# A change to a kernel

A Trainium2 kernel in Tile. Each change is traced through the code before it is run; then its result is given, and at the end why.

## The inputs

From the reference program:

~~~python
D_MODEL = 2048
BATCH = 1
SEQ = 512
DEPTH = 1
MEM_LEN = 256
EPS = 1e-6
NEG = -1e30
BIG = 1e30
NSA_HEADS = 8
NSA_KV_HEADS = 2
NSA_GROUP = NSA_HEADS // NSA_KV_HEADS
NSA_DK = 128
NSA_DV = 128
CMP_LEN = 32
CMP_STRIDE = 16
CMP_HIDDEN = 256
SEL_BLOCK = 64
SEL_TOP = 16
WINDOW = 512
NSA_QBLOCK = 64
GLA_HEADS = 4
GLA_DK = 128
GLA_DV = 256
GLA_GATE_RANK = 16
GLA_GATE_NORM = 16.0
GLA_CHUNK = 64
D_MIX = NSA_HEADS * NSA_DV + GLA_HEADS * GLA_DV
MEM_HEADS = 4
MEM_DH = 128
D_FF = -(-8 * D_MODEL // (3 * 256)) * 256
IN_SIZES = (
    NSA_HEADS * NSA_DK,
    NSA_KV_HEADS * NSA_DK, NSA_KV_HEADS * NSA_DV,
    NSA_KV_HEADS * NSA_DK, NSA_KV_HEADS * NSA_DV,
    NSA_KV_HEADS * NSA_DK, NSA_KV_HEADS * NSA_DV,
    3 * NSA_HEADS,
    GLA_HEADS * GLA_DK, GLA_HEADS * GLA_DK,
    GLA_HEADS * GLA_DV,
    GLA_GATE_RANK,
    GLA_HEADS * GLA_DV,
)
D_IN = sum(IN_SIZES)
kernel_name = 'hymba_nsa_gla_alibi_memory_block'
~~~

The reference program's inputs, by name, type and shape:

~~~text
x: float32 [1, 512, 2048]
mem: float32 [1, 256, 2048]
g_mix: float32 [1, 2048]
w_in: float32 [1, 2048, 5672]
b_nsa_gate: float32 [1, 24]
g_q: float32 [1, 128]
g_kc: float32 [1, 128]
g_ks: float32 [1, 128]
g_kw: float32 [1, 128]
pe_k: float32 [1, 32, 128]
pe_v: float32 [1, 32, 128]
w_ck1: float32 [1, 4096, 256]
w_ck2: float32 [1, 256, 128]
w_cv1: float32 [1, 4096, 256]
w_cv2: float32 [1, 256, 128]
g_nsa_out: float32 [1, 128]
w_gk2: float32 [1, 16, 512]
b_gk: float32 [1, 512]
g_gla_out: float32 [1, 256]
w_out: float32 [1, 2048, 2048]
g_cross: float32 [1, 2048]
g_mem: float32 [1, 2048]
w_cq: float32 [1, 2048, 512]
w_ck: float32 [1, 2048, 512]
w_cv: float32 [1, 2048, 512]
g_cq: float32 [1, 128]
g_ck: float32 [1, 128]
w_co: float32 [1, 512, 2048]
g_ffn: float32 [1, 2048]
w_gu: float32 [1, 2048, 11264]
w_down: float32 [1, 5632, 2048]
~~~

## The kernel

This version passes the check below. Parts that the changes do not touch are left out, as marked.

~~~python
import math
from contextlib import ExitStack
import numpy as np
import concourse.bass as bass
import concourse.tile as tile
from concourse import mybir
from concourse._compat import with_exitstack
F32 = mybir.dt.float32
F32R = mybir.dt.float32r
U32 = mybir.dt.uint32
AF = mybir.ActivationFunctionType
OP = mybir.AluOpType
AX = mybir.AxisListType
T = 512
D = 2048
KT = D // 128
MEM = 256
NT = T // 128
D_FF = 5632
NF = D_FF // 128
KP = KT // 2
NB = D_FF // 512
AHEAD = 150
EVICT = 170
NK = NF // 2
NH = 8
GH = 4
GATE_NORM = 16.0
EPS = 1e-6
HEAD_SCALE = 128.0 ** -0.5
LEVELS = (64, 32, 16, 8, 4, 2, 1)
UM = {s: 128 + 128 * n for n, s in enumerate(LEVELS)}
POFF = (0, 128, 384, 768)
PTB = 1
MIX_ORDER = (0, 1, 4, 5, 2, 3, 8, 9, 10, 11, 12, 6, 13, 14, 15, 7)
IN_ORDER = (1, 2, 8, 3, 9, 4, 10, 5, 11, 6, 12, 7, 13)
TOFF = (0, 512, 896, 1152)
W_SUM, W_NORM, W_LEVEL = 3, 2, 2
LAG = 3
SUMS = ((80, 190, 16), (222, 268, 4), (298, 311, 2), (323, 388, 10))
LATE_SUMS = 12
SV = {}
# ... lines 43 to 48 left out
NSV = _n
@with_exitstack
def hybrid_block(ctx: ExitStack, tc: tile.TileContext, x_t, mem_t, sv, cmat, umask, w_a, w_r67, w_v, w_vg, w_v3,
                 w_vsw, w_gk2, w_c1, w_c2, w_out, w_cq, w_ck, w_cv, w_co, w_gu, w_down, y_t):
    nc = tc.nc
    V, S, G, PE = nc.vector, nc.scalar, nc.gpsimd, nc.tensor
    const = ctx.enter_context(tc.tile_pool(name="const", bufs=1))
    held = ExitStack()
    pool_b = held.enter_context(tc.tile_pool(name="sbb", bufs=1))
    first = ExitStack()
    pool = first.enter_context(tc.tile_pool(name="sba", bufs=1, side="right"))
    LATE = {"X", "P", "PH", "PL", "Q", "n", "e", "st", "ss", "sm", "mn", "cf"}
    dram = ctx.enter_context(tc.tile_pool(name="dram", bufs=8, space=bass.MemoryType.DRAM))
    psp = ctx.enter_context(tc.tile_pool(name="ps", bufs=1, space=bass.MemoryType.PSUM))
    def sb(shape, tag, bufs, dt=F32):
        return (pool_b if tag in LATE else pool).tile(shape, dt, name=tag, tag=tag, bufs=bufs)
    def small(tag, bufs):
        return sb([128, 32], tag, bufs)
    def triple(tag):
        return small(tag, 2)[:, :3 * NT].rearrange("p (a i) -> p a i", i=NT)
    for tag, n, bufs in (("wh", 1024, 3), ("wl", 1024, 3), ("w", 1024, 2)):
        sb([128, n], tag, bufs, F32 if tag == "w" else F32R)
    def bank(tag):
        return psp.tile([128, 512], F32, name=tag, tag=tag, bufs={"mm": 3, "s": 2, "t": 2, "o": 1}[tag])
    BUFS = {"X": 32, "KV": 12, "M": 4, "Q": 4, "st": 4, "e": 2, "q1": 2, "n": 3, "on": 3, "rs": 1, "ss": 1}
    def row(tag, dt=F32):
        return sb([128, 512], tag, BUFS[tag], dt)
    last_mm = [None]
    def mm(*args, **kw):
        last_mm[0] = PE.matmul(*args, **kw)
    class Flows:
        def __init__(self):
            self.now, self.live, self.marks = 0, [], []
        def start(self, gen):
            f = [0, gen]
            self.live.append(f)
            self.step(f)
        def step(self, f):
            try:
                f[0] = self.now + next(f[1])
            except StopIteration:
                self.live.remove(f)
        def tick(self):
            self.now += 1
            while self.marks and self.marks[0][0] <= self.now:
                self.marks.pop(0)[1]()
            for f in list(self.live):
                if f[0] <= self.now:
                    self.step(f)
        def until(self, ready):
            while not ready():
                self.tick()
        def drain(self):
            self.until(lambda: not self.live)
    flows = Flows()
    td = [dram.tile([128, 2048], F32, name="td", tag="td", bufs=NK) for kp in range(NK)]
    def add_quarters(j, accumulate):
        dst = [td[i % NK][:, 1024 * (i // NK):1024 * (i // NK) + 1024] for i in (j, j - NK)]
        def go():
            if accumulate:
                i = G.dma_start(dst[0], dst[1] if j >= NK else w_down[1, j], accum_op=OP.add, max_dma_last_dim=2048)
            else:
                i = G.dma_start(dst[0], w_down[0 if j >= NK else 3, j % NK])
            tc.add_manual_dep(i.ins, last_mm[0].ins.name,
                              mybir.DependencyInfo(mybir.DependencyClass.Sync, mybir.DependencyReason.DATA),
                              reason="in its turn")
        return go
# ... lines 116 to 118 left out
    def split(hi, lo, src, gain=None):
        if gain is None:
            return S.copy(hi, src), V.tensor_sub(lo, src, hi)
        return (S.activation(hi, src, AF.Copy, scale=gain),
                V.scalar_tensor_tensor(lo, src, gain, hi, op0=OP.mult, op1=OP.subtract))
    last_cast = [None]
    def split_row(src, gain=None, tag="X"):
        pair = row(tag, F32R), row(tag, F32R)
        last_cast[0] = split(*pair, src, gain)[0]
        return pair
    class Weights:
        def __init__(self, src, cols, cut=1024, ahead=400, raws=(), step=1024):
            self.src, self.cols, self.cut, self.step, self.raws, self.parts = src, cols, cut, step, raws, []
            self.done = False
            if ahead:
                with tc.high_priority(offset=ahead):
                    while len(self.parts) * cut < cols:
                        self.load()
# ... lines 137 to 149 left out
        def __call__(self, a, n):
            if a // self.cut == len(self.parts):
                self.load()
            hi, lo = self.parts[a // self.cut]
            c = a % self.cut
            return hi[:, c:c + n], lo[:, c:c + n]
    def mm3(ps, lhs, rhs, start, stop, again=False):
        mm(ps, lhs[0], rhs[0], start=start, stop=False, skip_group_check=again)
        mm(ps, lhs[0], rhs[1], start=False, stop=False, skip_group_check=again)
        mm(ps, lhs[1], rhs[0], start=False, stop=stop, skip_group_check=again)
    def part(pair, a, n):
        return pair[0][:, a:a + n], pair[1][:, a:a + n]
    held_vecs = const.tile([128, 192], F32, name="vecs")
    vecs = held_vecs[:, :NSV]
    ident = const.tile([128, 128], F32, name="ident")
    cm = pool.tile([128, 640], F32, name="cm")
    nc.sync.dma_start(vecs, sv)
    S.preload_act_table_set("natural_log_exp_and_others")
    ones_r = pool.tile([128, 128], F32R, name="ones_r")
    dist, cdist = cm[:, 0:512], cm[:, 512:640]
    def vec(name, i=0, p=slice(0, 128)):
        a = SV[name][0] + i
        return vecs[p, a:a + 1]
    eps, one = vec("eps"), vec("one")
    ones = pool.tile([128, 64], F32, name="ones")
# ... lines 175 to 185 left out
    def inv_rms(dst, src, n, tmp):
        S.activation(dst, src, AF.Ln, bias=eps, scale=1.0 / n)
        S.activation(dst, dst, AF.Exp, scale=-0.5)
        S.activation(tmp, dst, AF.Square)
        V.scalar_tensor_tensor(tmp, src, n * EPS, tmp, op0=OP.add, op1=OP.mult)
        V.tensor_scalar(tmp, tmp, -0.5 / n, 1.5, op0=OP.mult, op1=OP.add)
        V.tensor_mul(dst, dst, tmp)
    def column_sums(sq, cols=T, tag="n", ps="s", wait=1, ahead=0):
        hi, lo = row(tag, F32R)[:, :cols], row(tag, F32R)[:, :cols]
        with tc.high_priority(offset=ahead):
            split(hi, lo, sq)
        yield wait
        ps = bank(ps)[:, :cols]
        mm(ps, ones_r, hi, start=True, stop=False)
        mm(ps, ones_r, lo, start=False, stop=True)
        return ps
    def token_norm(ss, n, cols=T):
        rs = row("rs")[:, :cols]
        ps = yield from column_sums(ss, cols, ahead=200)
        inv_rms(rs, ps, n, row("n")[:, :cols])
        return rs
    def token_norm_col(ss, n, tiles, more=None):
        ps = bank("s")
        for i in range(tiles):
            mm(ps[:, i:i + 1], ss[:, 128 * i:128 * i + 128], one, start=True, stop=more is None)
            if more is not None:
                mm(ps[:, i:i + 1], more[:, 128 * i:128 * i + 128], one, start=False, stop=True)
        rc = const.tile([128, 8], F32, name="rc", tag="rc", bufs=4)[:, :tiles]
        inv_rms(rc, ps[:, :tiles], n, const.tile([128, 32], F32, name="rt", tag="rt", bufs=1)[:, :tiles])
        return rc
# ... lines 216 to 221 left out
        sq = row("n")[:, :cols]
# ... lines 223 to 231 left out
    def wide(dt=F32):
        return sb([128, 544], "KS", 4, dt)
    def project(w, src, cols=T, m=128):
        ps = bank("mm")
        for kt in range(len(src)):
            mm3(ps[:m, :cols], w(m * kt, m), src[kt], start=kt == 0, stop=kt == len(src) - 1)
            if kt % (2 * T // cols) == 1:
                flows.tick()
        return ps[:m, :cols]
    def natural(src, lhs, cols, n, before=None, after=None, tags=("mm", "mm", "o", "mm"), fine=False):
        acc = [bank(tags[i]) for i in range(n)]
        for kq in range(4):
# ... lines 244 to 258 left out
    def natural_end(acc, a, b, r, dst):
        out = []
        for i, t in enumerate(acc):
            d = dst(i)
            out.append(d)
            if isinstance(d, tuple):
                split(*d, t[:, a:b], r[:, i:i + 1])
            else:
                S.activation(d, t[:, a:b], AF.Copy, scale=r[:, i:i + 1])
        return out
    def spill(t):
        d = dram.tile([128, 512], F32, name="spill")
        G.dma_start(d, t)
        return d
    xg = []
    ss = row("ss")
    first_x = []
    def load_x(kt):
        xr = row("st")
        with tc.high_priority(offset=0 if kt < 4 else 40 if kt < 8 else 100):
# ... lines 279 to 286 left out
        sq = row("n")
        with tc.high_priority(offset=200 if kt == KT - 1 else -20 if kt < 4 else 0):
            S.activation(sq, xr, AF.Square)
            V.tensor_add(ss, ss, sq)
    def x_ahead(kq):
        while kq and len(xg) < min(4 * kq + 4, KT):
            load_x(len(xg))
        if kq == 3:
            flows.start(x_norm())
    def x_lhs(kt, i):
        if kt == len(xg):
            load_x(kt)
        return part(xg[kt], 128 * i, 128)
    norm = {}
    def x_norm():
        norm["row"] = yield from token_norm(ss, D)
        norm["col"] = token_norm_col(ss, D, NT)
# ... lines 304 to 309 left out
    rc2 = small("rc2", 1)[:, :NT]
# ... lines 311 to 317 left out
    gates = pool.tile([128, NT, 24], F32, name="gates")
    def in_tile(n):
        return project(Weights(w_a[n], 2048), xg)
# ... lines 321 to 332 left out
        S.activation(gates, gates, AF.Exp, scale=-1.0)
        V.tensor_scalar(gates, gates, 1.0, None, op0=OP.add)
# ... lines 335 to 351 left out
    fold = pool.tile([128, 64], F32, name="fold")
# ... lines 353 to 355 left out
    def steps(t, *dims):
        return type(t)(t.tensor, t.offset, [t.ap[0], *dims])
    def block(j):
        a = 128 * (j // 2) if j % 2 else 256 + 128 * (j // 2)
        return slice(a, a + 128)
# ... lines 361 to 366 left out
        S.activation(t1, pz, AF.Abs, bias=b)
        S.activation(t1, t1, AF.Exp, scale=-1.0)
        S.activation(t1, t1, AF.Ln, bias=one)
        la = row("q1")
        V.tensor_scalar(la, pz, b, 0.0, op0=OP.add, op1=OP.min)
# ... lines 372 to 382 left out
        at = sb([128, 1280], "P", 2)
        G.memset(at[:, :512], 0.0)
        diag = at[:, :512].rearrange("p (j i) -> p j i", i=128)
        def place(s, ps):
            if s == 0:
                m = um[0][:, 0:128][:, None, :].to_broadcast([128, NT, 128])
                V.copy_predicated(diag, m, ps.rearrange("p (j i) -> p j i", i=128))
                return
            c = UM[s]
            k = 64 // s
            m = um[c // 512][:, c % 512:c % 512 + 128].rearrange("p (u n s) -> p u n s", u=2, s=s)
            V.copy_predicated(steps(at, (256 + s, 2), (128, 2), (2 * s, k), (1, s)),
                              m[:, :, None].to_broadcast([128, 2, 2, k, s]),
                              steps(ps, (s, 2), (128, 2), (2 * s, k), (1, s)))
# ... lines 397 to 402 left out
        def level(s, ex):
            def v(t):
                return t.rearrange("p (n t s) -> p n t s", t=2, s=s)
            V.tensor_mul(v(ex)[:, :, 0], v(k)[:, :, 0], v(ex)[:, :, 0])
            if s == 256:
                for a, b in ((256, 384), (384, 256)):
                    V.tensor_mul(ex[:, a:a + 128], q[:, b:b + 128], ex[:, a:a + 128])
            else:
                V.tensor_mul(v(ex)[:, :, 1], v(q)[:, :, 0 if s == 128 else 1], v(ex)[:, :, 1])
            return ex
# ... lines 413 to 461 left out
        before = None
# ... lines 463 to 489 left out
        sq, s1 = row("on"), row("on")
# ... lines 491 to 527 left out
    def compress_unit(acc, which, lu, halves):
        w = Weights(w_c1[which, lu], 2048)
        for l in range(8):
            c = 128 * (l % 4)
            hi, lo = w(256 * l, 256)
            both = (acc[:, :256], halves[l // 4][:, c:c + 128], hi)
            high = (acc[:64, :256], halves[l // 4][:, c:c + 64], lo)
            first, last = lu == 0 and l == 0, lu == 3 and l == 7
            for i, m in enumerate((both, high) if first else (high, both)):
                mm(*m, start=first and i == 0, stop=last and i == 1)
            if l % 4 == 3:
                flows.tick()
# ... lines 540 to 546 left out
        S.activation(h1, pre, AF.Exp, scale=-1.0)
        V.tensor_scalar(h1, h1, 1.0, None, op0=OP.add)
# ... lines 549 to 558 left out
    def short_rows(n):
        us = []
        for kv in range(2):
            ps = in_tile(n + kv)
            u = row("KV")
            V.tensor_mul(u, ps, rs)
            us.append(u)
        return us
# ... lines 567 to 569 left out
    vc = pool.tile([96, 256], F32R, name="vc")
    done = set()
    def finish(gen, name):
        yield from gen
        done.add(name)
# ... lines 575 to 612 left out
    def nsa_head(h, ps):
# ... lines 614 to 617 left out
        sq = row("n")
# ... lines 619 to 629 left out
        V.tensor_scalar(sl, sl, slope, None, op0=OP.mult)
# ... lines 631 to 637 left out
        def coefficients(b):
            V.reciprocal(cf[:, b, :], sm[:, b, :])
            V.tensor_mul(cf[:, b, :], cf[:, b, :], gates[:, :, 3 * h + b])
        pc, pc3 = sb([128, NT, 32], "pc", 1), sb([128, NT, 3, 32], "pc3", 1)
        def visible(i, s):
            V.scalar_tensor_tensor(pc[:, i], cdist[:, 32 * i:32 * i + 32], sl[:, i:i + 1], s, op0=OP.mult, op1=OP.add)
        def weigh_blocks():
            V.tensor_reduce(mn[:, 0, :], pc, axis=AX.X, op=OP.min)
            V.tensor_sub(pc, mn[:, 0, :][:, :, None].to_broadcast([128, NT, 32]), pc)
            V.tensor_mul(pc, pc, sc[:, :, None].to_broadcast([128, NT, 32]))
            S.activation(pc, pc, AF.Exp)
            V.reduce_sum(sm[:, 0, :], pc, axis=AX.X)
            coefficients(0)
            V.tensor_mul(pc3, pc[:, :, None, :].to_broadcast([128, NT, 3, 32]),
                         cf[:, 0, :][:, :, None, None].to_broadcast([128, NT, 3, 32]))
        ps_ = []
        def scale(b):
            coefficients(1 + b)
            for i in range(NT):
                n = 128 * (i + 1)
                pi = ps_[b][:, POFF[i]:POFF[i] + n]
                V.tensor_scalar(pi, pi, cf[:, 1 + b, i:i + 1], None, op0=OP.mult)
# ... lines 660 to 694 left out
        for b in range(2):
            pt = sb([128, 1280], "PH", PTB, F32R), sb([128, 1280], "PL", PTB, F32R)
            def turn(j):
                n = 128 * (NT - j)
                tp = bank("t")
                for i in range(j, NT):
                    PE.transpose(tp[:, 128 * (i - j):128 * (i - j) + 128],
                                 ps_[b][:, POFF[i] + 128 * j:POFF[i] + 128 * j + 128], ident)
                split(*part(pt, TOFF[j], n), tp[:, :n])
            def weigh(j):
                n = 128 * (NT - j)
                mm3(o[:, 128 * j:], part(vsw[j], 256 * b + 128 * kv, 128), part(pt, TOFF[j], n),
                    start=False, stop=b == 1 and j == NT - 1)
# ... lines 708 to 720 left out
        sq = row("on")
# ... lines 722 to 735 left out
    def swish_gate(m, ps):
        t = row("st")
        G.dma_start(t, mix[8 + m])
        r1, e = row("q1"), row("st")
        V.tensor_mul(r1, ps, rs)
        S.activation(e, r1, AF.Exp, scale=-1.0)
        S.activation(e, e, AF.Ln, bias=one)
        S.activation(e, e, AF.Exp, scale=-1.0)
        V.tensor_mul(r1, r1, e)
        V.tensor_mul(t, t, r1)
        mix[8 + m] = spill(t) if m < 6 else t
# ... lines 747 to 772 left out
    ss = row("ss")
    x1g, x1d = [], []
    mem = {"k": [], "v": []}
    def load_mem(kt, hi, lo, raw, squares):
        t = row(raw)
        (nc.sync if squares else G).dma_start(t, mem_t[:, MEM * kt:MEM * kt + 512])
# ... lines 779 to 785 left out
        sq = row("n" if kt else "rs")
        S.activation(sq, t, AF.Square)
        if kt:
            V.tensor_add(mem["ss"], mem["ss"], sq)
# ... lines 790 to 808 left out
    def mem_norm():
        s = mem["ss"][:, :MEM]
        V.tensor_add(s, s, mem["ss"][:, MEM:])
        yield 1
        mem["col"] = token_norm_col(s, D, 2)
# ... lines 814 to 817 left out
        ss, f, tmp = [small(t, 2)[:, :8] for t in ("sm", "mn", "cf")]
# ... lines 819 to 843 left out
    def project_keys():
        flows.start(mem_norm())
        acc_k = [bank("t"), bank("t")]
        for kq in range(4):
            w = Weights(w_ck[kq], 2048)
            for k in range(4):
                kt = 4 * kq + k
                for i in range(2):
                    mm3(acc_k[i], part(mem["k"][kt], 128 * i, 128), w(512 * k, 512), start=kt == 0, stop=kt == KT - 1)
                flows.tick()
        flows.start(mem_keys(acc_k))
# ... lines 855 to 862 left out
    for m in range(KT):
        ps = begun[m] if m < 2 else project(Weights(w_out[m], 2048), mixp)
        added = V.tensor_add(xs[m], ps, xs[m])
        if m % 2 == 0:
            x1d.append(dram.tile([128, 1024], F32, name="x1", tag="x1", bufs=KP))
# ... lines 868 to 875 left out
        if 2 <= m < 10:
            with tc.issue_after(squared.ins), tc.issue_after(added.ins), tc.issue_after(x_in.ins):
                place_mem(m - 2)
        if m == 10:
            project_keys()
    rc = []
    def cross_norm(ss):
        yield 1
        r = token_norm_col(ss, D, NT)
        r2 = const.tile([128, 8], F32, name="rc", tag="rc", bufs=4)[:, :4]
        V.tensor_mul(r2, r, r)
        rc.extend((r, r2))
    flows.start(cross_norm(ss))
    oc = []
    def cross_head(h, ps, wait):
# ... lines 891 to 894 left out
        sq = row("n")
        S.activation(sq, ps, AF.Square)
        yield 3
        pn = bank("s")
        for i in range(NT):
            mm(pn[:, i:i + 1], sq[:, 128 * i:128 * i + 128], one, start=True, stop=True)
        cf = triple("cf")
        sc, tmp, v = cf[:, 0], cf[:, 1], cf[:, 2]
# ... lines 903 to 907 left out
        for a in range(2):
            yield 1
            s = bank("s")
            for i in range(2):
                mm3(s[:, MEM * i:MEM * i + MEM], part(q, 128 * (2 * a + i), 128), part(ckp, MEM * h, MEM),
                    start=True, stop=True)
            p = row("e")
            two = slice(2 * a, 2 * a + 2)
            V.tensor_reduce(mn[:, 0, two], s.rearrange("p (i n) -> p i n", i=2), axis=AX.X, op=OP.max, negate=True)
            V.tensor_mul(mn[:, 0, two], mn[:, 0, two], sc[:, two])
            for i in range(2):
                j = 2 * a + i
                S.activation(p[:, MEM * i:MEM * i + MEM], s[:, MEM * i:MEM * i + MEM], AF.Exp,
                             bias=mn[:, 0, j:j + 1], scale=sc[:, j:j + 1], accum_out=sm[:, 0, j:j + 1])
            V.reciprocal(mn[:, 1, two], sm[:, 0, two])
            for i in range(2):
                j = 2 * a + i
                pi = p[:, MEM * i:MEM * i + MEM]
                V.tensor_scalar(pi, pi, mn[:, 1, j:j + 1], None, op0=OP.mult)
            halves.append(p)
        yield 3
# ... lines 929 to 942 left out
    sb([128, 24], "pad", 1)
    first.close()
    pool1 = ctx.enter_context(tc.tile_pool(name="sb1", bufs=1, side="right", reuse_waits="tile"))
    BUFS2 = {"T2": 8, "raw": 3, "qh": 5, "ql": 4, "PA": 16, "PB": 16, "C": 8, "hT": 1}
    COLS2 = {"raw": 2048, "qh": 1024, "ql": 1024, "PB": 1280}
    def sb1(tag, dt=F32):
        return pool1.tile([128, COLS2.get(tag, 512)], dt, name=tag, tag=tag, bufs=BUFS2[tag])
    for tag in ("T2", "raw", "qh", "ql"):
        sb1(tag)
    pool1.tile([128, 24], F32, name="pad")
    done_split = [None]
    def split_cols(raw, a, n):
        hi, lo = sb1("qh", F32R), sb1("ql", F32R)
        done_split[0] = split(hi[:, :n], lo[:, :n], raw[:, a:a + n])
        return hi, lo
    def wide_weights(src, ahead, queue):
        with tc.high_priority(offset=ahead):
            raw = sb1("raw")
            w = []
            for a in (0, 1024):
                queue.dma_start(raw[:, a:a + 1024], src[:, a:a + 1024])
                w.append(split_cols(raw, a, 1024))
        return lambda a, n: part(w[a // 1024], a % 1024, n)
    def behind(splits, h, wait=0):
        with tc.issue_after(splits[0].ins), tc.issue_after(splits[1].ins):
            flows.start(cross_head(h, qs[h], wait))
    def mem_again(n):
        with tc.high_priority(offset=150):
            load_mem(2 * n, row("X", F32R), row("X", F32R), "st", False)
    ws = [wide_weights(w_cq[h], 400, G) for h in (2, 3)]
    behind(done_split[0], 0)
    behind(done_split[0], 1, 4)
    qs.append(project(ws[0], x1g))
    wv = []
    def value_weights(j):
        with tc.high_priority(offset=150):
            if j % 2 == 0:
                wv.append(sb1("raw"))
            raw, a = wv[j // 2], 1024 * (j % 2)
            nc.sync.dma_start(raw[:, a:a + 1024], w_cv[j // 2, :, a:a + 1024])
            return split_cols(raw, a, 1024)
    halves = [value_weights(0)]
    behind(done_split[0], 2, 3)
    qs.append(project(ws[1], x1g))
    mem_again(0)
    with tc.issue_after(mem["split"][0].ins), tc.issue_after(mem["split"][1].ins):
        halves.append(value_weights(1))
    behind(mem["split"], 3)
    acc_v = [bank("mm"), bank("mm")]
    for j in range(8):
# ... lines 993 to 996 left out
        order = [(k, i) for k in range(2) for i in range(2)]
        for k, i in order if j < 7 else sorted(order, key=lambda o: o[1]):
            kt = 2 * j + k
            mm3(acc_v[i], part(mem["v"][kt], 128 * i, 128), part(halves[j], 512 * k, 512),
                start=kt == 0, stop=kt == KT - 1)
        flows.tick()
        flows.tick()
    cv = natural_end(acc_v, 0, 512, mem["col"], lambda i: row("st"))
    def co_part(ps, w, m, hs):
        for h in hs:
            mm3(ps, part(w, 256 * h + 128 * (m % 2), 128), oc[h], start=h == 0, stop=h == 3)
    both_raw = {}
    def raw_pair(p):
        both_raw[p] = raw = sb1("raw")
        if p < KP:
            nc.sync.dma_start(raw[:, :1024], w_co[p])
        if 0 <= p - LAG < KP:
            nc.sync.dma_start(raw[:, 1024:1536], w_gu[0, p - LAG, :, 1536:2048])
            nc.sync.dma_start(raw[:, 1536:2048], w_gu[0, p - LAG, :, 0:512])
    def co_weights(p, ahead=60):
        with tc.high_priority(offset=ahead):
            raw_pair(p)
            return split_cols(both_raw[p], 0, 1024)
# ... lines 1020 to 1033 left out
    pool2 = ctx.enter_context(tc.tile_pool(name="sb2", bufs=1, reuse_waits="tile"))
    def sb2(tag, dt=F32):
        return pool2.tile([128, COLS2.get(tag, 512)], dt, name=tag, tag=tag, bufs=BUFS2[tag])
    for tag in ("C", "hT", "PA", "PB"):
        sb2(tag)
    x1 = []
    for g in x1d:
        if len(x1) < 8:
            for c in (0, 512):
                t = sb2("PA")
                G.dma_start(t, g[:, c:c + 512])
                x1.append(t)
        else:
            t = sb2("PB")
            G.dma_start(t[:, :1024], g)
            x1 += [t[:, c:c + 512] for c in (0, 512)]
    for m in range(4):
        co_part(ps4[m], ws[m // 2], m, (3,))
    ss, ssd = sb2("hT"), dram.tile([128, 512], F32, name="ss", tag="ss", bufs=1)
    combos, x2d = [], []
    def begin_combos(m, x):
        if m % 2 == 0:
            if m < KT - 2:
                t = sb2("PB")
                both = t[:, 0:512], t[:, 512:1024], t
            else:
                both = sb2("C"), sb2("C")
            combos.append(both)
        both = combos[-1]
        S.activation(both[m % 2], x, AF.Copy, scale=vec("g_ffn", m))
        if m % 2:
            first = sb2("PA", F32R), sb2("PA", F32R)
            combos[-1] = [first, None, both]
            if m < KT - 1:
                q = both[2][:, :1024].rearrange("p (a c) -> p a c", a=2)[:, :, :256]
                split(*[t.rearrange("p (a c) -> p a c", a=2) for t in first], q)
            else:
                for i in range(2):
                    split(*part(first, 256 * i, 256), both[i][:, :256])
    def form_sums(kp):
        both = combos[kp][2]
        a, b = [[t[:, 256 * i:256 * i + 256] for i in range(2)] for t in both[:2]]
        s1 = both[2][:, 1024:] if kp < KP - 1 else sb2("C")[:, :256]
        V.tensor_add(s1, a[1], b[1])
        V.tensor_sub(a[1], a[0], a[1])
        V.tensor_sub(a[0], s1, a[0])
        V.tensor_sub(b[0], b[0], a[0])
        rest = sb2("PB", F32R), sb2("PB", F32R)
        combos[kp][1] = rest
        if kp < KP - 1:
            split(*rest, both[2])
        else:
            split(*part(rest, 0, 512), both[0])
            split(*part(rest, 512, 512), both[1])
            split(*part(rest, 1024, 256), s1)
    def factor(kp, a, i):
        return part(combos[kp][a > 1], 256 * (0, 1, 3, 4, 0, 1, 2)[a] + 128 * i, 128)
    def add_tile(m):
        xr = x1[m]
        if m < 4:
            ps = ps4[m]
        else:
            ps = bank("mm")
            co_part(ps, ws[m // 2], m, range(4))
        V.tensor_add(xr, ps, xr)
        if m % 4 == 0:
            x2d.append(dram.tile([128, 2048], F32, name="x2", tag="x2", bufs=4))
        S.dma_start(x2d[-1][:, 512 * (m % 4):512 * (m % 4) + 512], xr)
        begin_combos(m, xr)
        sq = ss if m == 0 else sb2("C")
        S.activation(sq, xr, AF.Square)
        if m == 1:
            G.dma_start(ssd, sq)
        elif m:
            G.dma_start(ssd if m % 2 else ss, sq, accum_op=OP.add)
    kept = [None] * KP
    def weights_1(n, kp):
        raw = sb1("raw")
        nc.sync.dma_start(raw[:, :1536], w_gu[n, kp, :, 512:2048])
        V.tensor_sub(raw[:, 0:1024], raw[:, 0:1024], raw[:, 512:1536])
        a = split_cols(raw, 0, 1024)
        V.tensor_add(raw[:, 1536:2048], raw[:, 0:512], raw[:, 1024:1536])
        kept[kp] = sb1("T2")
        S.copy(kept[kp], raw[:, 1536:2048])
        b = split_cols(raw, 1024, 1024)
        return part(b, 512, 512), part(b, 0, 512), part(a, 0, 512), part(a, 512, 512)
    def weights_2(n, kp):
        raw = sb1("raw")
        nc.sync.dma_start(raw[:, :1024], w_gu[n, kp, :, 0:1024])
        V.tensor_sub(raw[:, 1024:1536], raw[:, 0:512], kept[kp])
        a = split_cols(raw, 0, 1024)
        b = split_cols(raw, 1024, 512)
        return part(a, 0, 512), part(b, 0, 512), part(a, 512, 512)
    def weights_a(kp):
        p = kp + LAG
        with tc.high_priority(offset=60):
            if p >= KP:
                if p not in both_raw:
                    both_raw[p] = raw = sb1("raw")
                    for i in range(2):
                        if kp + i < KP:
                            nc.sync.dma_start(raw[:, 1024 * i:1024 * i + 512], w_gu[0, kp + i, :, 1536:2048])
                            nc.sync.dma_start(raw[:, 1024 * i + 512:1024 * i + 1024], w_gu[0, kp + i, :, 0:512])
                            both_raw[p + i] = raw
                a = split_cols(both_raw[p], 1024 * ((p - KP) % 2), 1024)
            else:
                a = split_cols(both_raw[p], 1024, 1024)
        return part(a, 0, 512), part(a, 512, 512)
    splits_b = {}
    def weights_b(n, kp):
        raw = sb1("raw")
        nc.sync.dma_start(raw[:, :1536], w_gu[n, kp, :, 512:2048])
        V.tensor_sub(raw[:, 0:1024], raw[:, 0:1024], raw[:, 512:1536])
        a = split_cols(raw, 0, 1024)
        V.tensor_add(raw[:, 1536:2048], raw[:, 0:512], raw[:, 1024:1536])
        kept[kp] = sb1("T2")
        S.copy(kept[kp], raw[:, 1536:2048])
        b = split_cols(raw, 1536, 512)
        splits_b[kp] = done_split[0]
        return part(b, 0, 512), part(a, 0, 512), part(a, 512, 512)
    def weights_c(n, kp):
        raw = sb1("raw")
        nc.sync.dma_start(raw[:, :1024], w_gu[n, kp, :, 0:1024])
        V.tensor_sub(raw[:, 0:512], raw[:, 0:512], kept[kp])
        a = split_cols(raw, 0, 1024)
        return part(a, 0, 512), part(a, 512, 512)
    def product(banks, kp, a, w, start, stop, again):
        for i in range(2):
            mm3(banks[i], factor(kp, a, i), w, start=start, stop=stop, again=again)
    PHASE_1 = (4, 0, 5, 3)
    PHASE_2 = (1, 2, 6)
    def phase(load, banks, plan, middle, last, fresh, ahead, extra, fence=()):
        ws = {}
        def weights(kp):
            with tc.high_priority(offset=AHEAD if kp > 1 else ahead), ExitStack() as behind:
                if kp == 2:
                    for i in fence:
                        behind.enter_context(tc.issue_after(i.ins))
                ws[kp] = load(kp)
        for kp in range(2):
            weights(kp)
        for p, a in enumerate(plan):
            for kp in range(2):
                product(banks[p], kp, a, ws[kp][p], fresh and kp == 0, False, not fresh)
        for kp in range(2, KP):
            weights(kp)
            for p in last if kp == KP - 1 else middle:
                product(banks[p], kp, plan[p], ws[kp][p], False, kp == KP - 1, not fresh)
            for go in extra.get(kp, ()):
                go()
    GRP = [range(g, min(g + 2, NB)) for g in range(0, NB, 2)]
    hd = [dram.tile([128, 7 * 512 * len(g)], F32, name="h", tag=f"h{g[0]}", bufs=1) for g in GRP]
    def turn(hs, n, k, tag="s"):
        def go():
            ps = [bank(tag), bank(tag)]
            for f in range(2):
                c = 256 * k + 128 * f
                for i in range(NT):
                    PE.transpose(ps[f][:, 128 * i:128 * i + 128], hs[i][:, c:c + 128], ident)
            e, o, a, b = [sb1("T2") for _ in range(4)]
            S.copy(e, ps[0])
            S.copy(o, ps[1])
            x, y = slice(0, 256), slice(256, 512)
            V.tensor_sub(a[:, x], e[:, y], o[:, y])
            V.tensor_sub(b[:, x], e[:, x], e[:, y])
            V.tensor_sub(a[:, y], a[:, x], e[:, x])
            V.tensor_add(b[:, y], o[:, x], a[:, y])
            d = hd[n // 2].rearrange("q (p c) -> q p c", p=7)
            c = 512 * (n % 2) + 256 * k
            S.dma_start(d[:, 0, c:c + 256], e[:, x])
            for p, t in ((1, o), (3, a), (5, b)):
                S.dma_start(d[:, p:p + 2, c:c + 256], t.rearrange("q (p c) -> q p c", p=2))
        return go
    first_banks = [bank("t"), bank("t")], [bank("s"), bank("s")]
    def first_products(kp, w):
        for i, banks in enumerate(first_banks):
            product(banks, kp, i, w[i], kp == 0, kp == KP - 1, False)
    for p in range(KP):
        if 1 <= p < KP - 1:
            ws.append(co_weights(p + 1))
        if p >= LAG:
            w = weights_a(p - LAG)
        for m in (2 * p, 2 * p + 1):
            add_tile(m)
        if p >= LAG:
            first_products(p - LAG, w)
        if 0 < p < KP - 1:
            form_sums(p - 1)
    for kp in range(KP - LAG, KP):
        first_products(kp, weights_a(kp))
    tw = {(step, kp): dram.tile([128, 1024], F32, name="tw", tag="tw", bufs=8) for kp in range(4) for step in (1, 3)}
    def make_sum(step, kp, accumulate):
        def go():
            src = ((w_down[0, kp], w_down[1, kp]) if step == 1 else (w_down[2, kp], td[kp][:, 1024:]))[accumulate]
            if accumulate:
                i = G.dma_start(tw[step, kp], src, accum_op=OP.add, max_dma_last_dim=2048)
            else:
                i = G.dma_start(tw[step, kp], src)
            tc.add_manual_dep(i.ins, last_mm[0].ins.name,
                              mybir.DependencyInfo(mybir.DependencyClass.Sync, mybir.DependencyReason.DATA),
                              reason="in its turn")
        return go
    assert len(sums) == 2 * LATE_SUMS
    ready_made = sums + [make_sum(*k, accumulate) for k in tw for accumulate in range(2)]
    def two_sums():
        return {kp: [ready_made.pop(0)] for kp in (3, 7) if ready_made}
    rc2 = []
    gate = []
    hs = None
    fence = ()
    for n in range(NB):
        if n == 0:
            b1, bp = first_banks
            u, c11 = [sb2("C") for _ in range(2)], [sb2("C") for _ in range(2)]
            with tc.high_priority(offset=2 * EVICT):
                for i in range(2):
                    fa = S.copy(u[i], b1[i])
                for i in range(2):
                    fv = V.tensor_add(c11[i], u[i], bp[i])
            bu, b2, b3 = [bank("mm"), bank("mm")], [bank("mm"), bank("o")], [bank("t"), bank("t")]
            def last_sums():
                with tc.high_priority(offset=AHEAD):
                    for kp in (KP - 2, KP - 1):
                        with tc.issue_after(splits_b[kp - KP + 3][0].ins), tc.issue_after(splits_b[kp - KP + 3][1].ins):
                            form_sums(kp)
            phase(lambda kp: weights_b(n, kp), (bu, b2, b3), (4, 5, 3), (1, 2, 0), (0, 1, 2), True, 40,
                  {2: [last_sums]}, (fa, fv))
        else:
            b1 = c11 = [bank("mm"), bank("mm")]
            bu = [bank("s"), bank("s")]
            b2 = [bank("t"), bank("t")]
            b3 = [bank("mm"), bank("o")]
            phase(lambda kp: weights_1(n, kp), (bu, b1, b2, b3), PHASE_1, (2, 3, 1, 0), (1, 0, 2, 3), True, AHEAD, two_sums(),
                  fence)
            u = [sb2("C") for _ in range(2)]
        c22 = [sb2("C") for _ in range(2)]
        with tc.high_priority(offset=EVICT):
            for i in range(2):
                if n:
                    fa = S.copy(u[i], b1[i])
                V.tensor_add(u[i], u[i], bu[i])
            for i in range(2):
                V.tensor_add(c22[i], u[i], b2[i])
            for i in range(2):
                fv = V.tensor_add(c22[i], c22[i], b3[i])
        extra = {}
        if hs:
            extra = {2: [turn(hs, n - 1, 0)], 4: [turn(hs, n - 1, 1)], 6: [lambda: gate.append(last_mm[0])]}
            extra.update(two_sums())
        if n == 0:
            def scales():
                ss2 = sb2("C")
                G.dma_start(ss2, ssd)
                rc2.append(token_norm_col(ss, D, NT, ss2))
            phase(lambda kp: weights_c(n, kp), (b2, b3), (2, 6), (0, 1), (0, 1), False, AHEAD, {3: [scales]}, (fv,))
            rc2 = rc2[0]
        else:
            phase(lambda kp: weights_2(n, kp), (b1, b2, b3), PHASE_2, (1, 0, 2), (0, 1, 2), False, AHEAD, extra,
                  (fa, fv))
        g1, g2 = [sb2("C") for _ in range(2)], [sb2("C") for _ in range(2)]
        with tc.high_priority(offset=EVICT):
            for i in range(2):
                fa = S.activation(g1[i], c11[i], AF.Silu, scale=rc2[:, i:i + 1])
            for i in range(2):
                V.tensor_add(g2[i], u[i], b2[i])
            for i in range(2):
                fv = V.tensor_add(u[i], u[i], b3[i])
        fence = fa, fv
        for i in range(2):
            S.activation(g2[i], g2[i], AF.Silu, scale=rc2[:, 2 + i:3 + i])
        for i in range(2):
            V.scalar_tensor_tensor(g1[i], u[i], rc2[:, i:i + 1], g1[i], op0=OP.mult, op1=OP.mult)
        for i in range(2):
            V.scalar_tensor_tensor(g2[i], c22[i], rc2[:, 2 + i:3 + i], g2[i], op0=OP.mult, op1=OP.mult)
        hs = g1 + g2
    STEPS = ((6,), (0, 3), (4, 5), (1, 2))
    quad = [(i, j) for i in range(2) for j in range(2)]
    groups, dw = {}, {}
    SPLIT_AT = {(1, 3): (1, 6)}
    for s in (1, 2, 3):
        SPLIT_AT[s, 4], SPLIT_AT[s, 5] = (s, 10), (s, 14)
        if s > 1:
            SPLIT_AT[s, 0], SPLIT_AT[s, 1], SPLIT_AT[s, 2], SPLIT_AT[s, 3] = (s - 1, 18), (s, 2), (s, 4), (s, 6)
    h_raw = {}
    def split_h(step, g):
        n = 512 * len(GRP[g])
        for a in STEPS[step]:
            hi, lo = sb2("PB", F32R), sb2("PB", F32R)
            split(hi[:, :n], lo[:, :n], h_raw.pop((a, g))[:, :n])
            groups[a, g] = hi, lo
    def load_h(step, g):
        n = 512 * len(GRP[g])
        for a in STEPS[step]:
            raw = h_raw[a, g] = sb2("PB")
            i = G.dma_start(raw[:, :n], hd[g][:, a * n:a * n + n])
            if step == 0 and g in (2, 3):
                tc.add_manual_dep(i.ins, gate[-1].ins.name,
                                  mybir.DependencyInfo(mybir.DependencyClass.Sync, mybir.DependencyReason.DATA),
                                  reason="in its turn")
        if (step, g) not in SPLIT_AT:
            split_h(step, g)
    def late_splits(step, kp):
        for (s, g), at in SPLIT_AT.items():
            if at == (step, kp):
                with tc.issue_after(done_split[0][0].ins), tc.issue_after(done_split[0][1].ins):
                    split_h(s, g)
    def load_w(step, kp):
        with tc.high_priority(offset=AHEAD):
            raw = sb1("raw")
            x, y = raw[:, :1024], raw[:, 1024:]
            if step == 0:
                nc.sync.dma_start(x, w_down[3, kp])
                nc.sync.dma_start(y, w_down[3, kp + 1])
            elif step == 1:
                nc.sync.dma_start(x, w_down[0, kp])
                nc.sync.dma_start(y, tw.get((1, kp), w_down[1, kp]))
            elif step == 2:
                nc.sync.dma_start(raw, td[kp])
                x, y = y, x
# ... lines 1353 to 1365 left out
    def down_product(step, r, kp, which):
        a, c = STEPS[step][r], 256 * (kp % 4)
        fresh = (step, r) != (2, 0)
        for x in which:
            i, j = quad[x]
            mm3(banks[r][x], part(groups[a, kp // 4], c + 128 * i, 128), part(dw[step, kp][r], 512 * j, 512),
                start=fresh and kp == 0, stop=kp == NK - 1, again=not fresh)
    res = {}
    def turn_x2(m, raw):
        b, j = m // 8, m % 8 // 4
        if m % 8 == 0:
            res[1, b] = [sb1("T2") for _ in range(4)]
            if b:
                res[0, b] = [sb2("C") for _ in range(4)]
            else:
                res[0, b] = [sb2("PA") for _ in range(4)]
        ps = bank("t")
        for i in range(NT):
# ... lines 1384 to 1387 left out
    def store(x, a, b):
        i, j = quad[x]
        c = 1024 * b + 512 * j
        nc.sync.dma_start(y_t[2 * a + i, :, c:c + 512], res[a, b][x])
    def gather(op, a, b, src, x, last=False, halves=False):
        if halves:
            i, j = quad[x]
            for c, queue in ((0, nc.sync), (256, nc.scalar)):
                op(res[a, b][x][:, c:c + 256], res[a, b][x][:, c:c + 256], src[x][:, c:c + 256])
                n = 1024 * b + 512 * j + c
                queue.dma_start(y_t[2 * a + i, :, n:n + 256], res[a, b][x][:, c:c + 256])
            return
        op(res[a, b][x], res[a, b][x], src[x])
        if last:
            store(x, a, b)
    def gather_all(*steps):
        for s in steps:
            for x in range(4):
                gather(*s[:4], x, *s[4:])
    ADD, SUB = V.tensor_add, V.tensor_sub
    SETS = ("mm", "o", "t", "t"), ("s", "s", "mm", "mm")
# ... lines 1409 to 1411 left out
    for step, plan in enumerate(STEPS):
        rs_ = range(len(plan))
        if step == 0:
            banks[0] = banks[1]
        elif step == 1:
            banks = [[bank(t) for t in SETS[r]] for r in rs_]
        elif step == 2:
            banks[1] = [bank(t) for t in SETS[1]]
        else:
            banks = [[bank(t) for t in SETS[r]] for r in rs_]
        for kp in range(NK):
# ... lines 1423 to 1425 left out
            if kp in (1, NK - 1):
                for r in rs_ if kp == 1 or step == 2 else reversed(rs_):
                    for x in range(4):
                        for k in (kp - 1, kp):
                            down_product(step, r, k, (x,))
                        if step == 3 and kp == NK - 1:
                            gather(ADD, *((0, 0), (1, 0))[r], banks[r], x, True, (r, x) == (0, 3))
            elif 1 < kp < NK - 2:
                for r in rs_:
                    down_product(step, r, kp, range(4))
            if step == 0 and kp % 2 and 5 <= kp < 21:
                for m in (kp - 5, kp - 4):
                    if m % 4 == 0:
                        raw = sb1("raw")
                        nc.sync.dma_start(raw, x2d[m // 4])
                    turn_x2(m, raw)
            if step == 0 and kp in (2, 4):
                turn(hs, NB - 1, kp // 2 - 1, "t")()
            if step == 0 and kp in (5, 11):
                load_h(0, len(GRP) - (2 if kp == 5 else 1))
            if step < 3 and kp % 4 == 3:
                load_h(step + 1, kp // 4)
        if step < 3:
            load_h(step + 1, len(GRP) - 1)
        with tc.high_priority(offset=EVICT):
            if step == 0:
                gather_all((ADD, 0, 1, banks[0]))
            elif step == 1:
                gather_all((ADD, 0, 1, banks[1]), (ADD, 1, 1, banks[1]), (ADD, 0, 0, banks[0]))
            elif step == 2:
                u = [sb2("C") for x in range(4)]
                for x in range(4):
                    S.copy(u[x], banks[0][x])
# ... lines 1459 to 1461 left out
        if step == 2:
            for x in range(4):
                store(x, 0, 1)
            gather_all((SUB, 1, 1, u, True), (ADD, 1, 0, u))
_OUT = (4, 128, 2048)
def _a_tiles(w):
    k, n = w.shape
    return np.ascontiguousarray(w.reshape(k // 128, 128, n // 128, 128).transpose(2, 1, 0, 3)).reshape(
        n // 128, 128, k)
def _b_group(w):
    return np.ascontiguousarray(w.reshape(4, 4, 128, w.shape[1]).transpose(0, 2, 1, 3)).reshape(4, 128, -1)
# ... lines 1473 to 1501 left out
    tiles = []
# ... lines 1503 to 1512 left out
    def col(v):
        return v.reshape(-1, 128).T
    sv = np.zeros((128, NSV), f)
    def put(name, v):
        s = SV[name]
        sv[:, s[0]:s[1]] = v
# ... lines 1519 to 1528 left out
    def c1(w):
        return np.ascontiguousarray(w.reshape(4, 8, 128, 256).transpose(0, 2, 1, 3)).reshape(4, 128, 2048)
    def c2(w):
        return w.reshape(2, 128, 128).transpose(1, 0, 2)
# ... lines 1533 to 1552 left out
def kernel(**inputs):
    import concourse.bacc as bacc
    from concourse.bass_utils import run_bass_kernel_spmd
    arrays = _pack(inputs)
    nc = bacc.Bacc("TRN2", target_bir_lowering=False, num_devices=1)
    args = [nc.dram_tensor(k, v.shape, mybir.dt.from_np(v.dtype), kind="ExternalInput").ap()
            for k, v in arrays.items()]
    args.append(nc.dram_tensor("out_0_dram", _OUT, F32, kind="ExternalOutput").ap())
    with tile.TileContext(nc) as tc:
        hybrid_block(tc, *args)
    r = run_bass_kernel_spmd(nc, [arrays], core_ids=[0])
    return r.results[0]["out_0_dram"].reshape(1, T, D)
~~~

## The check

Each version is built for the chip and then run in the instruction-level simulator with its race detector on. The run must end, and the outputs must be finite and agree with the reference within bounds. A version can fail by a data race, a semaphore race, a deadlock, NaN or inf, wrong values, a read of memory that it has not written, or a refusal by the build. The simulator fills memory that was never written with NaN and refuses most reads of bytes that still belong to an earlier tile. Tile gives a tile its slot at its first write; tiles of one tag take their slots in the order in which the code first writes them, while other ready work may be reordered; a deadlock over slots is found when the kernel is built. The race detector takes semaphore waits and drains, with what follows from them, as order. Queue order serves between TensorE's matmuls and transposes, except in the row-tile case below; on another engine it does not order a compute instruction's write after an earlier compute instruction's read, whatever the distance. It also counts as data races, when nothing orders them, two engines on one PSUM bank and 32-partition quadrant, reads included; two matmuls from different row tiles of one tiling mode into one bank and quadrant; and two Pool instructions in which different Q7 cores both read or both write the same 16 partitions, the cores being counted from each operand's start partition. A wait on an engine's compute instruction covers its earlier compute instructions. Most reads of SBUF or PSUM bytes last written under another tensor's name are refused, padding included.

## Change 1, to the kernel above

~~~diff
--- before.py
+++ after.py
@@ -1100,12 +1100,26 @@
             x2d.append(dram.tile([128, 2048], F32, name="x2", tag="x2", bufs=4))
         S.dma_start(x2d[-1][:, 512 * (m % 4):512 * (m % 4) + 512], xr)
         begin_combos(m, xr)
-        sq = ss if m == 0 else sb2("C")
-        S.activation(sq, xr, AF.Square)
-        if m == 1:
-            G.dma_start(ssd, sq)
-        elif m:
-            G.dma_start(ssd if m % 2 else ss, sq, accum_op=OP.add)
+    squares = {}
+    def load_square(m, gate):
+        t = squares[m] = sb2("C") if m else ss
+        i = G.dma_start(t, x2d[m // 4][:, 512 * (m % 4):512 * (m % 4) + 512])
+        tc.add_manual_dep(i.ins, gate.ins.name,
+                          mybir.DependencyInfo(mybir.DependencyClass.Sync, mybir.DependencyReason.DATA),
+                          reason="in its turn")
+    def add_squares(now, then):
+        def go():
+            with tc.issue_after(done_split[0][0].ins):
+                for m in now:
+                    S.activation(squares[m], squares[m], AF.Square)
+            for m in now:
+                if m == 1:
+                    G.dma_start(ssd, squares[m])
+                elif m:
+                    G.dma_start(ssd if m % 2 else ss, squares[m], accum_op=OP.add)
+            for m in then:
+                load_square(m, last_mm[0])
+        return go
     kept = [None] * KP
     def weights_1(n, kp):
         raw = sb1("raw")
@@ -1256,14 +1270,21 @@
                     for kp in (KP - 2, KP - 1):
                         with tc.issue_after(splits_b[kp - KP + 3][0].ins), tc.issue_after(splits_b[kp - KP + 3][1].ins):
                             form_sums(kp)
+            for m in range(5):
+                load_square(m, last_mm[0])
             phase(lambda kp: weights_b(n, kp), (bu, b2, b3), (4, 5, 3), (1, 2, 0), (0, 1, 2), True, 40,
-                  {2: [last_sums]}, (fa, fv))
+                  {2: [last_sums], 3: [add_squares((0, 1, 2), (5, 6))], 4: [add_squares((3, 4), (7, 8))],
+                   5: [add_squares((5, 6), (9, 10))], 6: [add_squares((7, 8), (11, 12))],
+                   7: [add_squares((9, 10), (13, 14))]}, (fa, fv))
         else:
             b1 = c11 = [bank("mm"), bank("mm")]
             bu = [bank("s"), bank("s")]
             b2 = [bank("t"), bank("t")]
             b3 = [bank("mm"), bank("o")]
-            phase(lambda kp: weights_1(n, kp), (bu, b1, b2, b3), PHASE_1, (2, 3, 1, 0), (1, 0, 2, 3), True, AHEAD, two_sums(),
+            extra = two_sums()
+            if n == 1:
+                extra[4] = [scales]
+            phase(lambda kp: weights_1(n, kp), (bu, b1, b2, b3), PHASE_1, (2, 3, 1, 0), (1, 0, 2, 3), True, AHEAD, extra,
                   fence)
             u = [sb2("C") for _ in range(2)]
         c22 = [sb2("C") for _ in range(2)]
@@ -1281,30 +1302,42 @@
             extra = {2: [turn(hs, n - 1, 0)], 4: [turn(hs, n - 1, 1)], 6: [lambda: gate.append(last_mm[0])]}
             extra.update(two_sums())
         if n == 0:
-            def scales():
-                ss2 = sb2("C")
-                G.dma_start(ss2, ssd)
-                rc2.append(token_norm_col(ss, D, NT, ss2))
-            phase(lambda kp: weights_c(n, kp), (b2, b3), (2, 6), (0, 1), (0, 1), False, AHEAD, {3: [scales]}, (fv,))
-            rc2 = rc2[0]
+            phase(lambda kp: weights_c(n, kp), (b2, b3), (2, 6), (0, 1), (0, 1), False, AHEAD,
+                  {3: [add_squares((11, 12), (15,))], 5: [add_squares((13, 14), ())], 7: [add_squares((15,), ())]}, (fv,))
         else:
             phase(lambda kp: weights_2(n, kp), (b1, b2, b3), PHASE_2, (1, 0, 2), (0, 1, 2), False, AHEAD, extra,
                   (fa, fv))
-        g1, g2 = [sb2("C") for _ in range(2)], [sb2("C") for _ in range(2)]
+        g1 = [sb2("C") for _ in range(2)] if n else c11
+        g2 = [sb2("C") for _ in range(2)]
         with tc.high_priority(offset=EVICT):
-            for i in range(2):
-                fa = S.activation(g1[i], c11[i], AF.Silu, scale=rc2[:, i:i + 1])
+            if n:
+                for i in range(2):
+                    fa = S.activation(g1[i], c11[i], AF.Silu, scale=rc2[0][:, i:i + 1])
             for i in range(2):
                 V.tensor_add(g2[i], u[i], b2[i])
             for i in range(2):
                 fv = V.tensor_add(u[i], u[i], b3[i])
-        fence = fa, fv
-        for i in range(2):
-            S.activation(g2[i], g2[i], AF.Silu, scale=rc2[:, 2 + i:3 + i])
-        for i in range(2):
-            V.scalar_tensor_tensor(g1[i], u[i], rc2[:, i:i + 1], g1[i], op0=OP.mult, op1=OP.mult)
-        for i in range(2):
-            V.scalar_tensor_tensor(g2[i], c22[i], rc2[:, 2 + i:3 + i], g2[i], op0=OP.mult, op1=OP.mult)
+        fence = (fa, fv) if n else (fv,)
+        def gates(u=u, c22=c22, g1=g1, g2=g2, first=n == 0):
+            r = rc2[0]
+            if first:
+                for i in range(2):
+                    S.activation(g1[i], g1[i], AF.Silu, scale=r[:, i:i + 1])
+            for i in range(2):
+                S.activation(g2[i], g2[i], AF.Silu, scale=r[:, 2 + i:3 + i])
+            for i in range(2):
+                V.scalar_tensor_tensor(g1[i], u[i], r[:, i:i + 1], g1[i], op0=OP.mult, op1=OP.mult)
+            for i in range(2):
+                V.scalar_tensor_tensor(g2[i], c22[i], r[:, 2 + i:3 + i], g2[i], op0=OP.mult, op1=OP.mult)
+        if n:
+            gates()
+        else:
+            ss2 = sb2("C")
+            G.dma_start(ss2, ssd)
+            def scales(gates=gates, ss2=ss2):
+                with tc.issue_after(last_mm[0].ins):
+                    rc2.append(token_norm_col(ss, D, NT, ss2))
+                gates()
         hs = g1 + g2
     STEPS = ((6,), (0, 3), (4, 5), (1, 2))
     quad = [(i, j) for i in range(2) for j in range(2)]
~~~

### Trace

**Step 1. Inventory of the hunks.**
- `add_tile`: the square and its adds into `ss`/`ssd` go. `load_square` reads a 512-column slice of `x2d` into a "C" tile, or into `ss` (tag "hT") for m = 0, behind a Sync edge to a matmul. `add_squares` squares in place on ScalarE, issues GpSimd DMAs into `ssd`/`ss`, then loads more.
- n == 0, phase 1: five loads before the phase, then extras at kp 3 to 7.
- n ≥ 1, phase 1: `extra` is `two_sums()`, plus `scales` at kp 4 of n = 1.
- n == 0, phase 2: extras at kp 3, 5, 7, and `scales` is gone from there.
- End of a block: `g1` is `c11` for n = 0; the Silu and product work moves into `gates()`; `ss2 = sb2("C")` is loaded at the end of n = 0 and read in `scales` during n = 1. `fence` is `(fv,)` for n = 0.

**Step 2. Who writes what `load_square` reads?** `S.dma_start(x2d[-1][:, 512 * (m % 4):...], xr)` writes all four slices of each of the four `x2d` tiles in `add_tile`. For m = 14: tile 3, columns 1024 to 1535. For m = 15: 1536 to 2047. All are traced before the n loop, so Tile makes the DRAM read wait for its writer. Indices close.

**Step 3. Is `ssd` or `ss` read before it is written?** m = 0 loads `ss` and squares it in place. m = 1 writes `ssd` plainly; 3, 5, … add to it. Even m ≥ 2 add into `ss`. The first group is (0, 1, 2), so the plain write and the square both come before any add. Every m from 0 to 15 occurs exactly once: 0–2, 3–4, 5–6, 7–8, 9–10, 11–12, 13–14, 15. Accumulating DMAs are issued from GpSimd, as the Trainium skill's DMA page requires, and the tracked tiles order each behind the previous one.

**Step 4. Names.** `def gates` rebinds the name of the earlier `gates` tile, which `nsa_head` reads through its closure. Those heads are traced earlier, before `first.close()`. `rc2` stays a list, and every use takes `rc2[0]`. For n = 1 the use comes after the phase whose kp 4 runs `scales`, so the list is filled. Nothing here stops the trace.

**Step 5. "C" slots around the start of n = 0.** `BUFS2` gives "C" 8 slots. Held when the loop begins: two from `begin_combos` for m = 14, 15 (`both = sb2("C"), sb2("C")`), kept until `form_sums(7)`. Then `u` takes 2 and `c11` 2: six. Squares 1 and 2 make eight; 3 and 4 must wait. `s1` in `form_sums(7)` comes after them in code order. Can this resolve? Squares 1 and 2 are released at kp 3, whose splits depend on `raw`, `qh`, `ql` and not on `form_sums(7)`. Squares 3 and 4 take those slots and release them at kp 4. Then `s1` can be written, and only the products of kp 7 need it. This crowding delays but does not lock.

**Step 6. Slots at the end of phase 1 of n = 0.** Loads by extra: kp 3 gives 5, 6; kp 4 gives 7, 8; kp 5 gives 9, 10; kp 6 gives 11, 12; kp 7 gives 13, 14. The squares consumed by then are 0 to 10. Live: `u` 2, `c11` 2, squares 11, 12, 13, 14: eight. The next first write of the tag is `V.tensor_add(c22[i], u[i], b2[i])`, needing a ninth slot. Square 11 is released only after `add_squares((11, 12), (15,))` at kp 3 of phase 2, whose activations stand behind `done_split[0][0]`, the ScalarE copy of kp 3.

**Step 7. Can that copy happen before `c22`?** At kp 2, `fence` puts `V.tensor_sub(raw[:, 0:512], raw[:, 0:512], kept[kp])` after `fv`, which is the last `V.tensor_add(c22[i], c22[i], b3[i])`. The kp 2 `hi` copy reads that `raw`, so it follows `fv`. The kp 3 `hi` tile has the same tag "qh" and is first written after the kp 2 one. So `c22` waits for square 11's slot, square 11 for the kp 3 copy, that for the kp 2 copy, that for `fv`, and `fv` for `c22`. With first writes in code order this is a closed cycle.

**Step 8. Does it depend only on squares 13 and 14 preceding `c22`?** Yes; if `c22` could go first, this cycle would dissolve. So the end of the block is counted separately. After phase 2 of n = 0 suppose every square is released. Held: `u` 2, `c11` (now also `g1`) 2, `c22` 2: six. `V.tensor_add(g2[i], u[i], b2[i])` takes two more: eight. Then `ss2 = sb2("C")` and `G.dma_start(ss2, ssd)` need a ninth.

**Step 9. Which of the eight can be released before `ss2`?** `u` is read by `V.scalar_tensor_tensor(g1[i], u[i], r[:, i:i + 1], ...)`, `c22` by the matching line for `g2`, and `g1` and `g2` by the Silu lines and later by `turn`. All these reads are inside `gates` or after it. `gates` takes `r = rc2[0]`, appended by `token_norm_col(ss, D, NT, ss2)`, whose matmuls read `ss2` as `more`. So `ss2` waits for a slot that only `gates` can free, and `gates` waits for `ss2`. The former code ran `scales` in phase 2 at kp 3, before `g1` and `g2` existed, with `u`, `c11`, `c22` and `ss2` making seven.

**Step 10. Remaining places.** `token_norm_col` in n = 1 asks for `bank("s")`, of which `bu` holds two until the end of that phase. The bank request comes at kp 4, while `bu` is still accumulating in both "s" banks (`bufs` 2). `bu` is released by `V.tensor_add(u[i], u[i], bu[i])` after kp 7, and `u` there is a "C" tile, again behind `gates`. n = 1's `u`, first written by `S.copy(u[i], b1[i])`, needs "C" slots from the n = 0 set, freed by `gates`, which needs the norm, which needs an "s" bank. That is a further closed wait.

**Step 11. Weighing.** The data flow of the squares is sound. The slot counts are not: steps 6–7 lock on `c22`, and steps 8–9 lock on `ss2` with eight tiles held even if the first is avoided. Step 10 adds a third through the "s" banks. The slots are assigned when the kernel is built, so the forecast is a deadlock found by the build, before any value is computed.

Verdict before the run: it deadlocks (chance of passing: 3 in 100).

### Result

The version deadlocked.

~~~text
DeadlockException: Deadlock detected!
Tile raw_9799 (needed by I-9800, InstDMACopy from kernel.py::1170) is waiting for a slot of tag 'raw' (without tag= or offset=, a tile's tag is its name) of pool 'sb1' (bufs=3); all of that tag's slots are held by raw_9736, raw_9755, raw_9780.
Tile C_9690 (needed by I-9694, InstTensorTensor from kernel.py::1297) is waiting for a slot of tag 'C' (without tag= or offset=, a tile's tag is its name) of pool 'sb2' (bufs=8); all of that tag's slots are held by C_9349, C_9350, C_9351, C_9352, C_9646, C_9648, C_9686, C_9688.
If the tiles on a line above must be live at the same time, raise bufs= for their tag or give some of them another tag.
  line 1594, in kernel: with tile.TileContext(nc) as tc:
~~~

## Trying a fix

Steps 6 and 7 found it: C_9690 is `c22`, its eight slots held by `u`, `c11` and squares 11 to 14; raw_9799 waits behind. Squares 13 and 14 must load later. Steps 8 to 10's waits on `ss2` and the "s" banks need mending too.

~~~diff
--- before.py
+++ after.py
@@ -1276,5 +1276,5 @@
                   {2: [last_sums], 3: [add_squares((0, 1, 2), (5, 6))], 4: [add_squares((3, 4), (7, 8))],
                    5: [add_squares((5, 6), (9, 10))], 6: [add_squares((7, 8), (11, 12))],
-                   7: [add_squares((9, 10), (13, 14))]}, (fa, fv))
+                   7: [add_squares((9, 10), ())]}, (fa, fv))
         else:
             b1 = c11 = [bank("mm"), bank("mm")]
@@ -1304,5 +1304,6 @@
         if n == 0:
             phase(lambda kp: weights_c(n, kp), (b2, b3), (2, 6), (0, 1), (0, 1), False, AHEAD,
-                  {3: [add_squares((11, 12), (15,))], 5: [add_squares((13, 14), ())], 7: [add_squares((15,), ())]}, (fv,))
+                  {3: [add_squares((11, 12), (13, 14))], 5: [add_squares((13, 14), (15,))],
+                   7: [add_squares((15,), ())]}, (fv,))
         else:
             phase(lambda kp: weights_2(n, kp), (b1, b2, b3), PHASE_2, (1, 0, 2), (0, 1, 2), False, AHEAD, extra,
@@ -1333,10 +1334,7 @@
             gates()
         else:
-            ss2 = sb2("C")
-            G.dma_start(ss2, ssd)
-            def scales(gates=gates, ss2=ss2):
-                with tc.issue_after(last_mm[0].ins):
-                    rc2.append(token_norm_col(ss, D, NT, ss2))
-                gates()
+            G.dma_start(ss, ssd, accum_op=OP.add)
+            rc2.append(token_norm_col(ss, D, NT))
+            scales = gates
         hs = g1 + g2
     STEPS = ((6,), (0, 3), (4, 5), (1, 2))
~~~

Phase 2 holds six "C" tiles and at most two squares, and `g2` makes eight after the last square goes. Adding `ssd` into `ss` needs no ninth. The norm takes an "s" bank before `bu` and gives it back without `gates`, which still runs at kp 4 of n = 1 and frees `u` and `c22` for that block. The new risks are the DRAM-to-SBUF accumulate and some further slot order; both look small. Chance of passing: 84 in 100.

The patched version passed the check.

The run confirms that the patched slot order builds and that the outputs agree; the patched version was not run on a chip. The patch cures the fault. It gives up `ss2` and the norm at kp 4 of n = 1, so the second `bu` bank now waits for the norm. "Squares 13 and 14 must load later" is too strong: squares finished before `c22` would serve too. The mends for steps 8 to 10 were not tested alone.

## Why change 1 failed

The deciding rule, that tiles of one tag are first written in code order, is a stated rule of the check: it bars `c22` from going before squares 13 and 14. Before the change `add_tile` made the squares ahead of the n loop, and the second phase of n = 0 held `u`, `c11`, `c22` and `ss2`, seven "C" tiles, when `scales` ran.

On a chip. The build stops while the instructions are being ordered, so no program exists and nothing reaches a chip.

The trace in hindsight. The forecast was right; steps 6 and 7 decided it. The message settles the doubt in step 8 whether `c22` could go first: it could not. It also shows that the crowding of step 5 did not lock first. Steps 8 to 10 name later waits, hidden by the first and not run by themselves. The patched version has neither: `G.dma_start(ss, ssd, accum_op=OP.add)` replaces `ss2`, and the norm is traced at the end of n = 0, before `bu` asks for its banks, while `gates` stays at kp 4 of n = 1. Step 7 leaves out the "raw" line of the message, a consequence of the same fence.

To carry over. When loads into a shared tag are spread over a phase, count the live tiles at each later first write of that tag. Where no slot is free, check that whatever frees one does not wait, through a fence or any other chain, for that very write.
